# A change to a kernel

A Trainium2 kernel in raw Bass. Each change is traced through the code before it is run; then its result is given, and at the end why.

## The inputs

From the reference program:

~~~python
D_MODEL = 1024
BATCH = 1
SEQ = 512
DEPTH = 1
CHUNK = 64
BAND_PREV = 8
BAND = (BAND_PREV + 1) * CHUNK
REL_CLIP = 256
N_REL = REL_CLIP + CHUNK
W_A = D_MODEL // 2
HEAD_A = 64
H_A = W_A // HEAD_A
W_B = D_MODEL // 2
HEAD_B = 64
H_B = W_B // HEAD_B
DECAY_LORA = 64
A_LORA = 64
GATE_LORA = 128
D_FF = 4 * D_MODEL
ATT_COLS = 3 * W_A
RWKV_COLS = 3 * W_B + DECAY_LORA + A_LORA + GATE_LORA
GATE_COLS = 2 * D_MODEL
IN_COLS = ATT_COLS + RWKV_COLS + GATE_COLS
RMS_EPS = 1e-6
GN_EPS = HEAD_B * 1e-5
NEG_INF = -1e30
DEPTH_2 = 2
N_EVEN = (DEPTH_2 + 1) // 2
N_ODD = DEPTH_2 // 2
MIX_WIDTH = D_MODEL
HALF = MIX_WIDTH // 2
ML_HEADS = 4
ML_HD = HALF // ML_HEADS
ML_CHUNK = 64
FOX_HEADS = 8
FOX_HD = HALF // FOX_HEADS
FOX_QBLOCK = 128
SSM_HEADDIM = 64
SSM_HEADS = HALF // SSM_HEADDIM
SSM_GROUPS = 2
SSM_HPG = SSM_HEADS // SSM_GROUPS
SSM_STATE = 128
SSM_CONV = 4
SSM_CHUNK = 128
SSM_CONV_CH = HALF + 2 * SSM_GROUPS * SSM_STATE
POOL_WINDOWS = (2, 4, 8, 16)
FFN_CONV = 3
def setup_inputs(seed=0):
    out = dict(first_inputs(seed))
    for name, value in second_inputs(seed + 1).items():
        if name != "x":
            out[name + "_2"] = value
    return out
def setup_inputs(seed=0):
    import zlib
    import numpy as np
    out = dict(_drawn_inputs(seed))
    spreads = {}
    factors = {'ev_ml_norm_2': 8.0,
     'od_conv_b_2': 8.0,
     'od_d_skip_2': 8.0,
     'od_ssm_norm_2': 8.0,
     'od_pool_b_2': 8.0,
     'od_pool_scale_2': 2.824,
     'ffn_conv_b_2': 6.562}
    for name, (base, spread) in spreads.items():
        noise = np.random.default_rng([zlib.crc32(name.encode()), seed]).standard_normal(out[name].shape)
        drawn = base * np.exp(spread * noise) if base else spread * noise
        out[name] = __import__('jax').numpy.asarray(drawn.astype(out[name].dtype))
    for name, factor in factors.items():
        out[name] = (out[name] * factor).astype(out[name].dtype)
    return out
~~~

## The kernel

This version passes the check below. Parts that the changes do not touch are left out, as marked.

~~~python
from contextlib import ExitStack
import numpy as np
import concourse.bass as bass
from concourse import mybir
F32 = mybir.dt.float32
F32R = mybir.dt.float32r
BF16 = mybir.dt.bfloat16
I32 = mybir.dt.int32
ALU = mybir.AluOpType
ACT = mybir.ActivationFunctionType
AX_X = mybir.AxisListType.X
P = 128
T = 512
NT = T // P
D = 1024
KD = D // P
HALF = D // 2
KH = HALF // P
HEADS = 8
HD = 64
# ... lines 21 to 27 left out
RMS_EPS = 1e-6
LN_EPS = 1e-5
GN_EPS = HD * 1e-5
# ... lines 31 to 37 left out
SPLIT = 3
# ... lines 39 to 48 left out
def merge_order():
    order = [("gate", 0)]
# ... lines 51 to 55 left out
    at, out = 0, {}
# ... lines 57 to 62 left out
        self.sem, self.base = sem, 0
    def at(self, n):
        return self.base + n
    def close(self, n):
        self.base += n
class Chain:
    def __init__(self, sem):
        self.sem, self.n = sem, 0
# ... lines 71 to 74 left out
    def link(self, eng, ins):
        eng.wait_ge(self.sem, self.mark(ins))
class Weights:
    def __init__(self, raw, split, landed, high_done, low_done, unit_used, source, n_units):
        self.raw, self.split, self.landed, self.source, self.n_units = raw, split, landed, source, n_units
        self.high_done, self.low_done, self.unit_used = high_done, low_done, unit_used
        self.block, self.loaded, self.highs, self.lows, self.used = 0, 0, 0, 0, 0
# ... lines 82 to 88 left out
    def free(self, ins, signal=None, n=0):
        if self.block % UNIT == 0:
# ... lines 91 to 94 left out
            else:
                self.release.append((signal.sem, signal.at(n)))
# ... lines 97 to 105 left out
    def round_high(self, act, scalar, upto=None):
        while self.highs < (self.ahead() if upto is None else min(self.ahead(), upto)):
# ... lines 108 to 111 left out
            scalar.activation(self.split[:, u % SPLIT, 0, :], self.raw[:, u % RING, :],
                              ACT.Copy).then_inc(self.high_done, 1)
            self.highs += 1
    def subtract_low(self, pool, gpsimd, upto=None):
        while self.lows < (self.ahead() if upto is None else min(self.ahead(), upto)):
            u = self.lows
            pool.wait_ge(self.high_done, u + 1)
            gpsimd.tensor_tensor(self.split[:, u % SPLIT, 1, :], self.raw[:, u % RING, :],
                                 self.split[:, u % SPLIT, 0, :].bitcast(F32), ALU.subtract
                                 ).then_inc(self.low_done, 1)
            self.lows += 1
class Before:
    def __init__(self, pe, act, dve, pool, ready, counts):
        self.pe, self.act, self.dve, self.pool, self.ready, self.counts = pe, act, dve, pool, ready, counts
    def close(self):
        for signal, n in self.counts:
            signal.close(n)
def network(nc, x_t, vectors, constants, rel_rev, stream, bias_line, out_t, upto=None):
    n_units = stream.shape[0]
    ctx = ExitStack()
    with ctx:
        def sb(name, shape, dt=F32):
            return ctx.enter_context(nc.sbuf_tensor(name, shape, dt))
# ... lines 135 to 149 left out
        odd_split = split_over("odd_split", 0, KD)
# ... lines 151 to 154 left out
        ones = sb("ones", [P, T])
        col = sb("col", [P, 128])
# ... lines 157 to 161 left out
        def v(name, i=0, n=1, rows=P):
            a = vec_cols[name][0] + i
            return vec[0:rows, a:a + n]
# ... lines 165 to 168 left out
        eps_of = {RMS_EPS: c("eps", 0, 1), LN_EPS: c("eps", 1, 1), GN_EPS: c("eps", 2, 1)}
        one = ones[:, 0:1]
        dve_chain = Chain(sem("dve_chain"))
# ... lines 172 to 177 left out
        tile_ready = Signal(sem("tile_ready"))
        tile_read = Signal(sem("tile_read"))
        act_out = Signal(sem("act_out"))
        act_out2 = Signal(sem("act_out2"))
        dve_out = Signal(sem("dve_out"))
        dve_out2 = Signal(sem("dve_out2"))
        dve_out3 = Signal(sem("dve_out3"))
        high_out = Signal(sem("high_out"))
        low_out = Signal(sem("low_out"))
        pe_out = Signal(sem("pe_out"))
        pe_out2 = Signal(sem("pe_out2"))
        pe_out3 = Signal(sem("pe_out3"))
        dma_out = Signal(sem("dma_out"))
        norm_pe = Signal(sem("norm_pe"))
        norm_act = Signal(sem("norm_act"))
        norm_dve = Signal(sem("norm_dve"))
        norm_pool = Signal(sem("norm_pool"))
        norm_high = Signal(sem("norm_high"))
        norm_low = Signal(sem("norm_low"))
        norm_low2 = Signal(sem("norm_low2"))
        side_pe, side_act, side_dve = Signal(sem("side_pe")), Signal(sem("side_act")), Signal(sem("side_dve"))
        V, S, TE, G = nc.vector, nc.scalar, nc.tensor, nc.gpsimd
        def bank(b, a=0, n=T, rows=slice(0, P)):
            return ps[rows, b, a:a + n]
# ... lines 202 to 205 left out
        def split_product(pe, out, n_k, rhs, signal, n):
            for k in range(n_k):
                high, low = wts.take(pe)
# ... lines 209 to 214 left out
        def first_products(pe, rhs, ready):
            unit = wts.block // UNIT
            for k in range(UNIT):
                ready(pe, k)
                for m in range(2):
                    if k == 0:
                        pe.wait_ge(wts.low_done, unit + m + 1)
                    high, low = (wts.split[:, (unit + m) % SPLIT, h, k * P:(k + 1) * P] for h in range(2))
# ... lines 223 to 230 left out
        def product(pe, n_tiles, n_k, rhs, before=None, beside=None):
# ... lines 232 to 242 left out
        def weight_programs(block, act=True, before=None):
            u0 = wts.lows
            @block.sync
            def _(sp):
                wts.load(sp)
            @block.gpsimd
            def _(pool):
                if before is not None:
                    wts.subtract_low(pool, G, u0 + 1)
                    before.pool(pool)
                wts.subtract_low(pool, G)
            if act:
                @block.scalar
                def _(a):
                    wts.round_high(a, S)
        def of(t):
            return lambda half, k: t[:, half, k, :]
        def nothing(engine):
            pass
        def split_tiles(src, dst):
            def act(a):
                for t in range(KD):
                    S.activation(dst[:, 0, t, :], src(t), ACT.Copy).then_inc(norm_high.sem, 1)
            def dve(d):
                for t in range(KD):
                    d.wait_ge(norm_high.sem, norm_high.at(t + 1))
                    V.tensor_tensor(dst[:, 1, t, :], src(t), dst[:, 0, t, :].bitcast(F32),
                                    ALU.subtract).then_inc(norm_low.sem, 1)
            def ready(pe, t):
# ... lines 272 to 372 stand in the diff
            return lambda t: w[:, a + t, :]
        SQ_SUM, X_SUM, SQ, NEG_MEAN = 46, 47, 48, 45
        LAST_SQ = SQ + (KD - 1) % 2
        FACTOR, MEAN, SUMS = 7, 6, 5
        def factor_pe(pe, squares, n, sums=(), dve_n=1):
            for a, tiles in ((0, sums), (4, squares)):
                for i in range(NT):
                    for j, tile in enumerate(tiles):
                        ins = TE.matmul(bank(SUMS, a + i, 1), tile[:, tok(0, i)], one, start=(j == 0),
                                        stop=(j == len(tiles) - 1))
            ins.then_inc(norm_pe.sem, 1)
            pe.wait_ge(norm_dve.sem, norm_dve.at(dve_n))
            for b, at in ((FACTOR, 8), (MEAN, 4)) if sums else ((FACTOR, 8),):
                for i in range(NT):
# ... lines 387 to 399 stand in the diff
            if centre:
                dve.wait_ge(norm_pe.sem, norm_pe.at(1))
                dve_chain.link(dve, V.tensor_scalar(mean, bank(SUMS, 0, 4), -1.0 / D, None, ALU.mult))
                dve_chain.link(dve, V.tensor_tensor(var, mean, mean, ALU.mult))
                dve_chain.link(dve, V.scalar_tensor_tensor(var, bank(SUMS, 4, 4), 1.0 / D, var, ALU.mult,
                                                           ALU.subtract))
                V.tensor_scalar(var, var, 0.0, None, ALU.max).then_inc(norm_dve.sem, 1)
            dve.wait_ge(norm_act.sem, norm_act.at(n_act))
# ... lines 408 to 411 left out
            ins.then_inc(norm_dve.sem, 1)
# ... lines 413 to 420 left out
        def subtract_low(eng, src, t, sig):
            eng.tensor_tensor(xs[:, 1, t, :], src, xs[:, 0, t, :].bitcast(F32), ALU.subtract).then_inc(sig.sem, 1)
        def ready_split(pe, t):
            pe.wait_ge(norm_low.sem, norm_low.at((t + 1) // 2))
            pe.wait_ge(norm_low2.sem, norm_low2.at(t // 2 + 1))
        def scale_dve(dve, gain, tmp, n_dve, n_pe):
            def low(t):
                dve.wait_ge(norm_high.sem, norm_high.at(t + 1))
                subtract_low(V, w[:, tmp + t, :], t, norm_low)
            dve.wait_ge(norm_pe.sem, norm_pe.at(n_pe))
            for t in range(KD):
                V.scalar_tensor_tensor(w[:, tmp + t, :], xt(t), v(gain, t), bank(FACTOR), ALU.mult,
                                       ALU.mult).then_inc(norm_dve.sem, 1)
# ... lines 434 to 436 left out
        def scale_act(act, tmp, n_dve):
            for t in range(KD):
                act.wait_ge(norm_dve.sem, norm_dve.at(n_dve + t + 1))
                S.activation(xs[:, 0, t, :], w[:, tmp + t, :], ACT.Copy).then_inc(norm_high.sem, 1)
# ... lines 441 to 448 left out
        def first_norm():
            SQS, SUM, TMP = 30, 38, 40
            def pe(p):
                p.wait_ge(con_landed, 16)
                p.wait_ge(norm_act.sem, norm_act.at(KD))
                p.wait_ge(norm_dve.sem, norm_dve.at(1))
                factor_pe(p, (w[:, SUM, :], w[:, SQS + KD - 1, :]), 0, dve_n=2)
            def act(a):
                for t in range(KD):
                    if t % 2 == 0:
                        a.wait_ge(x_landed[t // 2], 16)
                    S.activation(w[:, SQS + t, :], xt(t), ACT.Square).then_inc(norm_act.sem, 1)
                a.wait_ge(con_landed, 16)
                factor_act(a, 1, RMS_EPS)
                wts.round_high(a, S, 2)
                scale_act(a, TMP, 2)
            def dve(d):
                for t in range(1, KD - 1):
                    d.wait_ge(norm_act.sem, norm_act.at(t + 1))
                    ins = V.tensor_tensor(w[:, SUM, :], w[:, SQS if t == 1 else SUM, :], w[:, SQS + t, :], ALU.add)
                    if t < KD - 2:
                        dve_chain.link(d, ins)
                ins.then_inc(norm_dve.sem, 1)
                factor_dve(d, KD + 1)
                d.wait_ge(vec_landed, 16)
                scale_dve(d, "pre_mix_g", TMP, 2, 2)
            return Before(pe=pe, act=act, dve=dve, pool=lambda p: scale_pool(p, TMP), ready=ready_scaled,
                          counts=((norm_pe, 2), (norm_act, KD + 1), (norm_dve, 2 + KD), (norm_high, KD),
                                  (norm_low, KD // 2), (norm_low2, KD // 2)))
        def add_normed(y0, gain):
            def scaled(t):
                return V.scalar_tensor_tensor(w[:, y0 + t, :], w[:, y0 + t, :], v(gain, t), bank(FACTOR), ALU.mult,
                                              ALU.mult)
# ... lines 482 to 484 left out
        def post_mix_pre_ffn():
            SQS, SUM, TMP = 8, 16, 20
            scaled, added = add_normed(0, "post_mix_g")
            def pe(p):
                factor_pe(p, (w[:, SQ_SUM, :], w[:, LAST_SQ, :]), 0)
                p.wait_ge(norm_act.sem, norm_act.at(1 + KD))
                p.wait_ge(norm_pool.sem, norm_pool.at(1))
                factor_pe(p, (w[:, SUM, :], w[:, SQS + KD - 2, :], w[:, SQS + KD - 1, :]), 2, dve_n=KD + 2)
            def act(a):
                factor_act(a, 1, RMS_EPS)
                for t in range(KD):
                    a.wait_ge(norm_dve.sem, norm_dve.at(t + 2))
                    S.activation(w[:, SQS + t, :], xt(t), ACT.Square).then_inc(norm_act.sem, 1)
                factor_act(a, 3, RMS_EPS)
                scale_act(a, TMP, KD + 2)
            def dve(d):
                factor_dve(d, 1)
                d.wait_ge(norm_pe.sem, norm_pe.at(2))
                in_pairs(d, scaled, added)
                factor_dve(d, KD + 2)
                scale_dve(d, "pre_ffn_g", TMP, KD + 2, 4)
# ... lines 506 to 513 left out
            return Before(pe=pe, act=act, dve=dve, pool=pool, ready=ready_scaled,
                          counts=((norm_pe, 4), (norm_act, KD + 2), (norm_dve, 2 * KD + 2), (norm_pool, 1),
                                  (norm_high, KD), (norm_low, KD // 2), (norm_low2, KD // 2)))
        def post_ffn():
            scaled, added = add_normed(36, "post_ffn_g")
            def act(a):
                factor_act(a, 1, RMS_EPS)
                for t in range(KD):
                    a.wait_ge(norm_dve.sem, norm_dve.at(t + 2))
                    S.activation(xs[:, 0, t, :], xt(t), ACT.Copy).then_inc(norm_high.sem, 1)
            def dve(d):
                factor_dve(d, 1)
                d.wait_ge(norm_pe.sem, norm_pe.at(2))
                in_pairs(d, scaled, added)
            def pool(p):
                for t in range(KD):
                    p.wait_ge(norm_high.sem, norm_high.at(t + 1))
                    subtract_low(G, xt(t), t, norm_low)
            return Before(pe=lambda p: factor_pe(p, (w[:, SQ_SUM, :], w[:, LAST_SQ, :]), 0), act=act, dve=dve,
                          pool=pool, ready=lambda p, t: p.wait_ge(norm_low.sem, norm_low.at(t + 1)),
                          counts=((norm_pe, 2), (norm_act, 1), (norm_dve, KD + 1), (norm_high, KD), (norm_low, KD)))
        def layer_norm(name, layer, split=True):
            def pe(p):
                factor_pe(p, (w[:, SQ_SUM, :], w[:, LAST_SQ, :]), 0, sums=(w[:, X_SUM, :], xt(KD - 1)), dve_n=2)
            def act(a):
                factor_act(a, 0, LN_EPS, centre=True, n_dve=1)
                for t in range(KD):
                    g, b = (v(name + part, KD * layer + t) for part in ("_g", "_b"))
                    a.wait_ge(norm_dve.sem, norm_dve.at(t + 3))
                    if split:
                        S.activation(xs[:, 0, t, :], xt(t), ACT.Identity, scale=g, bias=b).then_inc(norm_high.sem, 1)
                    S.activation(xt(t), xt(t), ACT.Identity, scale=g, bias=b).then_inc(norm_act.sem, 1)
            def dve(d):
                factor_dve(d, 1, centre=True)
                d.wait_ge(norm_pe.sem, norm_pe.at(2))
                in_pairs(d, lambda t: V.tensor_tensor(xt(t), xt(t), bank(FACTOR), ALU.mult),
                         lambda t: V.tensor_tensor(xt(t), xt(t), bank(MEAN), ALU.add).then_inc(norm_dve.sem, 1))
            def pool(p):
                for t in range(KD):
                    p.wait_ge(norm_act.sem, norm_act.at(t + 2))
                    p.wait_ge(norm_high.sem, norm_high.at(t + 1))
                    subtract_low(G, xt(t), t, norm_low)
            counts = ((norm_pe, 2), (norm_act, 1 + KD), (norm_dve, 2 + KD))
# ... lines 557 to 562 stand in the diff
                @block.tensor
                def _(pe):
                    for n in range(n_banks):
                        src = jobs[n // 4][0]
                        if n >= 4:
                            pe.wait_ge(tile_read.sem, tile_read.at(n - 3))
                        for t in range(4):
                            ins = TE.transpose(bank(n % 4, t * P, P), w[:, src + t, tok(0, n % 4)], ident)
                        ins.then_inc(tile_ready.sem, 1)
                @block.vector
                def _(dve):
                    for n in range(n_banks):
                        dst = jobs[n // 4][1] + n % 4
                        dve.wait_ge(tile_ready.sem, tile_ready.at(n + 1))
                        if scaled is None:
                            V.tensor_copy(w[:, dst, :], bank(n % 4)).then_inc(tile_read.sem, 1)
                        else:
                            V.tensor_tensor(w[:, dst, :].rearrange("p (h d) -> p h d", d=HD),
                                            bank(n % 4).rearrange("p (h d) -> p h d", d=HD),
                                            scaled(n % 4).unsqueeze(2).to_broadcast([P, HEADS, HD]),
# ... lines 583 to 589 stand in the diff
            left, part = w[0:n, rest, :], w[0:n, rounded, 0:256].bitcast(BF16)
            src = rows
            for k in range(3):
                dve_chain.link(dve, V.tensor_copy(part, src))
                ins = V.tensor_copy(row_parts(tile, j)[32 * k:32 * k + n], part)
                if k < 2:
                    ins = V.tensor_tensor(left, src, part, ALU.subtract)
                dve_chain.link(dve, ins)
                src = left
        def one_hot(hd, n):
            return one_head[0:PARTS, hd:hd + 1].to_broadcast([PARTS, n])
        def attention(kind, q0, k0, vt0, out0, scratch, parts=None, f_cols=None, bias0=None, gate0=None):
# ... lines 602 to 612 left out
            sums, negs, lows = (col[:, a:a + n_items] for a in (64, 96, 48))
# ... lines 614 to 629 left out
            with nc.Block() as block:
# ... lines 631 to 768 left out
                def _(act):
# ... lines 770 to 787 left out
                    def root(i):
                        act.wait_ge(high_out.sem, high_out.at(i + 1))
                        S.activation(col[:, 12:12 + heads], col[:, 8:8 + heads], ACT.Sqrt, scale=1.0 / dim,
                                     bias=eps_of[LN_EPS]).then_inc(side_act.sem, 1)
# ... lines 792 to 821 left out
                def _(sp):
                    for i in range(4):
                        sp.dma_start(x[:, 2 * i:2 * i + 2, :], x_t[2 * i * P:(2 * i + 2) * P].rearrange(
                            "(k p) t -> p k t", p=P)).then_inc(x_landed[i], 16)
                    sp.dma_start(con[:, :], constants).then_inc(con_landed, 16)
                    wts.load(sp, 1)
                    sp.dma_start(vec[:, :], vectors).then_inc(vec_landed, 16)
                    wts.load(sp, RING)
                    sp.dma_start(w[0:HEADS, 0, 0:BAND_BIAS], rel_rev).then_inc(bias_landed, 16)
                @block.vector
                def _(dve):
                    V.memset(ones[:, :], 1.0)
                    V.memset(one_head[:, :], 0.0)
                    V.memset(w[0:HEADS, 1:3, :], 0.0)
        YB, YA = 0, 4
        Q1 = 8
        def stage_qkv():
            line = w[0:HEADS, 1:3, :].rearrange("p a t -> p (a t)")
            before = first_norm()
            with nc.Block() as block:
                @block.tensor
                def _(pe):
                    product(pe, 12, KD, of(xs), before)
                @block.sync
                def _(sp):
                    sp.wait_ge(dve_out.sem, dve_out.at(1))
                    sp.dma_start(bias_line, line[:, 0:DIAG_PAD]).then_inc(dma_out.sem, 16)
                    sp.wait_ge(dma_out.sem, dma_out.at(16))
                    diagonals = bass.AP(bias_line.tensor, bias_line.offset + 1, [[1, P], [DIAG_PAD, HEADS], [1, T]])
                    sp.dma_start(w[:, 20:28, :], diagonals).then_inc(dma_out.sem, 16)
                    wts.load(sp)
                @block.gpsimd
                def _(pool):
                    wts.subtract_low(pool, G, 2)
                    before.pool(pool)
                    wts.subtract_low(pool, G)
                @block.scalar
                def _(act):
                    before.act(act)
                    for m in range(12):
                        wts.round_high(act, S, m + SPLIT)
                        act.wait_ge(tile_ready.sem, tile_ready.at(m + 1))
                        S.activation(w[:, Q1 + m, :], bank(m % 4), ACT.Copy,
                                     scale=HD ** -0.5 if m < 4 else 1.0).then_inc(tile_read.sem, 1)
# ... lines 866 to 1017 left out
                def _(pe):
                    product(pe, 14, KD, of(xs), beside=beside_pe)
                weight_programs(block, act=False)
                @block.scalar
                def _(act):
                    act.wait_ge(dve_out2.sem, dve_out2.at(1))
                    for n in range(14):
                        wts.round_high(act, S, u0 + n + SPLIT)
                        beside_act(act, n)
                        act.wait_ge(tile_ready.sem, tile_ready.at(n + 1))
                        if n >= 2:
                            act.wait_ge(dve_out.sem, dve_out.at(n - 1))
                        S.activation(pads[n % 2][:, 1:T + 1], bank(n % 4), ACT.Copy).then_inc(tile_read.sem, 1)
# ... lines 1031 to 1088 left out
                def _(dve):
                    V.memset(w[:, N4[0]:N4[0] + 4, :], 0.0)
                    V.memset(w[:, N4[1]:N4[1] + 4, :], 0.0)
                    dve_chain.link(dve, V.memset(z, 0.0))
# ... lines 1093 to 1257 left out
        def stage_merge():
            GA, MG = 24, 28
            SQS = 38
            norms = col[:, 64:96]
            by_head = c("same_head")[:, 0::HD]
            order = [(kind, m, j) for kind, m in merge_order() for j in range(2)]
# ... lines 1264 to 1296 left out
            with nc.Block() as block:
                @block.tensor
                def _(pe):
                    norm_mean(pe)
                    for n, (kind, m, j) in enumerate(order):
# ... lines 1302 to 1307 left out
                        src = (KD, of(xs)) if kind == "gate" else (KH, part((4, 0)[j]))
# ... lines 1309 to 1311 left out
                def _(act):
# ... lines 1313 to 1322 left out
                    S.activation(norms, bank(4, 0, 32), ACT.Sqrt, scale=1.0 / HD,
                                 bias=eps_of[GN_EPS]).then_inc(norm_act.sem, 1)
# ... lines 1325 to 1344 left out
                def _(dve):
# ... lines 1346 to 1356 left out
                    dve.wait_ge(norm_act.sem, norm_act.at(5))
                    V.reciprocal(norms, norms).then_inc(norm_dve.sem, 1)
                    normed, bonus = [], []
                    for t in range(4):
                        dve.wait_ge(norm_pe.sem, norm_pe.at(6 + t))
# ... lines 1362 to 1367 left out
                    for t in range(4):
                        dve.wait_ge(dve_chain.sem, bonus[t])
                        V.tensor_tensor(y[t], y[t], w[:, GG + t, :], ALU.mult).then_inc(norm_dve.sem, 1)
                    for t in range(4):
                        low_in(YB + t, 5 + t)
                    for m in range(KD):
                        ga, gb = w[:, GA + 2 * (m % 2), :], w[:, GA + 2 * (m % 2) + 1, :]
                        mg = w[:, MG + m % 2, :]
                        dve.wait_ge(tile_ready.sem, tile_ready.at(number["projection", m, 0]))
                        dve.wait_ge(tile_read.sem, tile_read.at(2 * m + 1))
                        V.tensor_tensor(mg, bank_of("projection", m, 0), ga, ALU.mult).then_inc(dve_out.sem, 1)
                        dve.wait_ge(tile_ready.sem, tile_ready.at(number["projection", m, 1]))
# ... lines 1380 to 1382 left out
                        V.tensor_tensor(mg, mg, gb, ALU.add).then_inc(dve_out.sem, 1)
                        dve.wait_ge(high_out.sem, high_out.at(m + 1))
# ... lines 1385 to 1389 left out
            norm_high.close(KD)
            norm_low.close(KD)
            tile_ready.close(4 * KD)
            tile_read.close(2 * KD)
            dve_out.close(2 * KD)
            high_out.close(KD)
        def stage_linear(n_k, src, mode, out=None, sums=None, before=None):
            centre = sums == "both"
            out = xt if mode == "residual" else out
            block0, u0 = wts.block, wts.highs
            shift = 1 if centre else 0
            def squares_added(k):
                return norm_dve.at(max(k, 1) + shift)
            with nc.Block() as block:
                @block.tensor
                def _(pe):
                    def first_mean(p):
                        p.wait_ge(tile_read.sem, tile_read.at(1))
                        TE.matmul(bank(FACTOR), w[:, NEG_MEAN, 0:P], xt(0), start=True,
                                  stop=True).then_inc(norm_pe.sem, 1)
                    if before is not None:
                        before.pe(pe)
                        first_products(pe, src, before.ready)
                    for m in range(0 if before is None else 2, KD):
# ... lines 1414 to 1417 left out
                        split_product(pe, bank(m % 4), n_k, src, tile_ready, m + 1)
                weight_programs(block, act=False, before=before)
                @block.scalar
                def _(act):
                    if before is not None:
                        wts.round_high(act, S, u0 + 1)
                        before.act(act)
                    for m in range(KD):
                        wts.round_high(act, S, (block0 + (m + 1) * n_k) // UNIT + SPLIT)
                        for t in () if sums is None or m == 0 else (0, 1) if m == 1 else (m,):
                            if centre and t == 0:
                                act.wait_ge(norm_dve.sem, norm_dve.at(1))
                            else:
                                act.wait_ge(tile_read.sem, tile_read.at(t + 1))
                            if t >= 2:
                                act.wait_ge(norm_dve.sem, squares_added(t - 2))
                            S.activation(w[:, SQ + t % 2, :], out(t), ACT.Square).then_inc(norm_act.sem, 1)
                @block.vector
                def _(dve):
                    def add_square(k):
                        dve.wait_ge(norm_act.sem, norm_act.at(k + 1))
                        a = w[:, SQ if k == 1 else SQ_SUM, :]
                        V.tensor_tensor(w[:, SQ_SUM, :], a, w[:, SQ + k % 2, :], ALU.add).then_inc(norm_dve.sem, 1)
                        dve.wait_ge(norm_dve.sem, squares_added(k))
                    if centre:
                        dve_chain.link(dve, V.memset(w[:, NEG_MEAN, 0:P], -1.0 / P))
                    if before is not None:
                        before.dve(dve)
                    for m in range(KD):
                        if centre and m >= 1:
                            dve_chain.link(dve, V.scalar_tensor_tensor(xt(m), xt(m), ALPHA, bank(FACTOR), ALU.mult,
                                                                       ALU.add))
                        if sums is not None and m >= 2:
                            add_square(m - 1)
                        dve.wait_ge(tile_ready.sem, tile_ready.at(m + 1))
                        if mode == "residual" and m == 0:
                            ins = V.scalar_tensor_tensor(xt(m), xt(m), ALPHA, bank(m % 4), ALU.mult, ALU.add)
                        elif mode == "copy":
                            ins = V.tensor_copy(out(m), bank(m % 4))
                        else:
                            ins = V.tensor_tensor(out(m), out(m), bank(m % 4), ALU.add)
                        ins.then_inc(tile_read.sem, 1)
                        if centre and m == 0:
                            dve.wait_ge(norm_pe.sem, norm_pe.at(1))
                            V.tensor_tensor(xt(0), xt(0), bank(FACTOR), ALU.add).then_inc(norm_dve.sem, 1)
                        if centre and 1 <= m < KD - 1:
                            dve.wait_ge(tile_read.sem, tile_read.at(m + 1))
                            if m == 1:
                                dve.wait_ge(norm_dve.sem, norm_dve.at(1))
                            dve_chain.link(dve, V.tensor_tensor(w[:, X_SUM, :], xt(0) if m == 1 else w[:, X_SUM, :],
                                                                xt(m), ALU.add))
            tile_ready.close(KD)
            tile_read.close(KD)
            if sums is not None:
                norm_act.close(KD)
                norm_dve.close(KD - 2 + shift)
            if centre:
                norm_pe.close(1)
            if before is not None:
                before.close()
        def stage_relu2_up(before=None):
# ... lines 1479 to 1481 left out
            with nc.Block() as block:
                @block.tensor
                def _(pe):
                    product(pe, n_tiles, KD, of(xs), before)
                weight_programs(block, act=False, before=before)
                @block.scalar
                def _(act):
                    def high(m):
                        act.wait_ge(dve_out.sem, dve_out.at(m + 1))
                        S.activation(hidden1[:, 0, m, :], w[:, SQ + m % 2, :], ACT.Copy).then_inc(high_out.sem, 1)
# ... lines 1492 to 1494 left out
                    for m in range(n_tiles):
                        wts.round_high(act, S, u0 + m + SPLIT)
                        act.wait_ge(tile_ready.sem, tile_ready.at(m + 1))
# ... lines 1498 to 1502 left out
                def _(dve):
                    if before is not None:
                        before.dve(dve)
                    for m in range(n_tiles):
# ... lines 1507 to 1509 left out
                        dve.wait_ge(high_out.sem, high_out.at(m + 1))
# ... lines 1511 to 1521 left out
        def stage_even_in():
            scale = {0: float(P) ** -0.5, 4: HD ** -0.5}
# ... lines 1524 to 1587 left out
                def _(pe):
                    product(pe, 28, KD, of(xs), before, gates_pe)
                weight_programs(block, act=False, before=before)
                @block.vector
                def _(dve):
                    before.dve(dve)
                    for m in range(28):
                        dve.wait_ge(tile_ready.sem, tile_ready.at(m + 1))
                        V.tensor_scalar(w[:, m, :], bank(m % 4), v("ev_b", m), scale.get(m // 4, 1.0), ALU.add,
                                        ALU.mult).then_inc(tile_read.sem, 1)
                        gates_dve(dve, m)
# ... lines 1599 to 1615 left out
        def stage_conv_ffn_up(layer):
# ... lines 1617 to 1619 left out
            with nc.Block() as block:
                @block.tensor
                def _(pe):
                    product(pe, 2 * FF2, KD, of(xs), before)
# ... lines 1624 to 1628 left out
                def _(act):
# ... lines 1630 to 1637 left out
                    for m in range(2 * FF2):
# ... lines 1639 to 1642 left out
                        S.activation(w[:, y0 + m % 4, :], bank(m % 4), ACT.Identity, scale=taps(m)[2],
                                     bias=v("ffn_b", layer * 44 + (m % 2) * FF2 + m // 2)).then_inc(act_out.sem, 1)
# ... lines 1645 to 1681 left out
        XTK, YS, PO = 16, 20, 24
        def stage_odd_in():
# ... lines 1684 to 1734 left out
            def pool_mean(dve, g):
                win, u = WINDOWS[g], w[:, PL + g, :]
                a, b = w[:, PO + g, :], w[:, 28 + g, :]
                src, s = u, 1
                while s < win:
                    dst = a if src is not a else b
                    V.tensor_copy(dst[:, 0:s], src[:, 0:s])
                    dve_chain.link(dve, V.tensor_tensor(dst[:, s:T], src[:, s:T], src[:, 0:T - s], ALU.add))
                    src, s = dst, 2 * s
# ... lines 1744 to 1751 left out
            with nc.Block() as block:
                @block.tensor
                def _(pe):
                    product(pe, 16, KD, of(xs), before, dt_pe)
                weight_programs(block, act=False, before=before)
                @block.scalar
                def _(act):
                    wts.round_high(act, S, u0 + SPLIT)
                    before.act(act)
                    for n, m in enumerate(ODD_ORDER):
# ... lines 1762 to 1766 left out
                        if m >= 4:
                            act.wait_ge(tile_ready.sem, tile_ready.at(n + 1))
                            S.activation(w[:, m, :], bank(n % 4), ACT.Identity, scale=v("conv_w", 24 + m - 4),
                                         bias=v("conv_b", m - 4)).then_inc(act_out.sem, 1)
# ... lines 1771 to 1809 left out
        def stage_ssd():
# ... lines 1811 to 1814 left out
            with nc.Block() as block:
# ... lines 1816 to 1846 left out
                def _(act):
                    for n, (g, j, hh) in enumerate(items):
                        wd = T - j * P
                        act.wait_ge(tile_ready.sem, tile_ready.at(n + 1))
                        if n >= 2:
                            act.wait_ge(dve_out.sem, dve_out.at(n - 1))
                        S.activation(e[n % 2][:, 0:wd], bank(2 + n % 2, 0, wd), ACT.Exp).then_inc(act_out.sem, 1)
                @block.vector
                def _(dve):
                    for n, (g, j, hh) in enumerate(items):
                        wd = T - j * P
                        dve.wait_ge(act_out.sem, act_out.at(n + 1))
                        if n >= 2:
                            dve.wait_ge(pe_out.sem, pe_out.at(n - 1))
                        V.tensor_tensor(m_[n % 2][:, 0:wd], bank((n // 4) % 2, 0, wd), e[n % 2][:, 0:wd],
                                        ALU.mult).then_inc(dve_out.sem, 1)
                    dve.wait_ge(pe_out.sem, pe_out.at(n_items))
# ... lines 1864 to 1872 left out
        def stage_last():
            last = layer_norm("ln2", 1, split=False)
            with nc.Block() as block:
                @block.tensor
                def _(pe):
                    last.pe(pe)
                @block.scalar
                def _(act):
                    last.act(act)
                @block.vector
                def _(dve):
                    last.dve(dve)
                @block.sync
                def _(sp):
                    for t in range(KD):
                        sp.wait_ge(norm_act.sem, norm_act.at(t + 2))
                        sp.dma_start(out_t[t * P:(t + 1) * P], x[:, t, :]).then_inc(dma_out.sem, 16)
# ... lines 1890 to 1896 stand in the diff
            ("v_tok", lambda: to_token_major([(Q1 + 8, 28)])),
            ("band", lambda: attention("band", Q1, Q1 + 4, 28, YA, range(32, 42), bias0=20)),
            ("rwkv_in", stage_rwkv_in),
            ("rwkv_chunks", stage_rwkv_chunks),
            ("merge", stage_merge),
            ("w_out", lambda: stage_linear(KD, of(merged_split), "copy", wt(0), sums="squares")),
            ("up_a", lambda: stage_relu2_up(post_mix_pre_ffn())),
            ("down_a", lambda: stage_linear(FF1 // 2, of(hidden1), "copy", wt(36))),
# ... lines 1905 to 1908 left out
            ("mlstm", lambda: attention("mlstm", 0, 4, 36, HM, (8, 9, 10, 11, 44, 45, 46), parts=ML_PARTS, gate0=12,
                                        f_cols=lambda i, hd: col[:, 16 + 4 * i + hd:17 + 4 * i + hd])),
            ("forget", lambda: attention("forget", 16, 20, 40, HF2, (4, 5, 6, 7, 8, 9, 10, 11), parts=FORGET_PARTS)),
            ("even_out", lambda: stage_linear(
                KD, of(even_split), "residual", sums="both",
                before=split_tiles(lambda t: w[:, t if t < 4 else HF2 + t - 4, :], even_split))),
            ("ffn_up_0", lambda: stage_conv_ffn_up(0)),
            ("ffn_down_0", lambda: stage_linear(FF2, of(hidden2), "residual", sums="both")),
# ... lines 1917 to 1926 stand in the diff
        ]
        for name, run in steps:
            run()
            if name == upto:
                break
# ... lines 1932 to 1960 left out
        at, k = cols[name]
# ... lines 1962 to 1978 left out
    put("ssm_norm", tiled(a["od_ssm_norm_2"]))
# ... lines 1980 to 2000 left out
        at, k = cols[name]
# ... lines 2002 to 2038 left out
~~~

## The check

Each version is built for the chip and then run in the instruction-level simulator with its race detector on. The run must end, and the outputs must be finite and agree with the reference within bounds. A version can fail by a data race, a semaphore race, a deadlock, NaN or inf, wrong values, a read of memory that it has not written, or a refusal by the build. The simulator fills memory that was never written with NaN and refuses most reads of bytes that still belong to an earlier tile.

## Change 1, to the kernel above

~~~diff
--- before.py
+++ after.py
@@ -272,101 +272,6 @@
                 pe.wait_ge(norm_low.sem, norm_low.at(t + 1))
             return Before(pe=nothing, act=act, dve=dve, pool=nothing, ready=ready,
                           counts=((norm_high, KD), (norm_low, KD)))
-        def norm(src, groups, mean_of, eps, gain, out, sums, centre=False, bias=None, add_to=None, sq0=0,
-                 factor0=None, split=None):
-            n_g = len(groups)
-            order = [(g, t) for g, ts in enumerate(groups) for t in ts]
-            size = len(groups[0])
-            factor0 = sq0 + 8 if factor0 is None else factor0
-            scaled = wt(sq0) if add_to is not None else out
-            final = add_to if add_to is not None else out
-            def subtract(eng, t):
-                return eng.tensor_tensor(split[:, 1, t, :], final(t), split[:, 0, t, :].bitcast(F32), ALU.subtract)
-            with nc.Block() as block:
-                @block.tensor
-                def _(pe):
-                    if centre:
-                        for g, ts in enumerate(groups):
-                            for i, t in enumerate(ts):
-                                ins = TE.matmul(bank(g % 4), sums, src(t), start=(i == 0), stop=(i == size - 1))
-                            ins.then_inc(pe_out.sem, 1)
-                    for g, ts in enumerate(groups):
-                        for i, t in enumerate(ts):
-                            pe.wait_ge(act_out.sem, act_out.at(g * size + i + 1))
-                            ins = TE.matmul(bank(4 + g % 4), sums, w[:, sq0 + g * size + i, :],
-                                            start=(i == 0), stop=(i == size - 1))
-                        ins.then_inc(tile_ready.sem, 1)
-                @block.scalar
-                def _(act):
-                    for n, (g, t) in enumerate(order):
-                        if centre:
-                            act.wait_ge(dve_out.sem, dve_out.at(n + 1))
-                        S.activation(w[:, sq0 + n, :], src(t), ACT.Square).then_inc(act_out.sem, 1)
-                    for g in range(n_g):
-                        act.wait_ge(tile_ready.sem, tile_ready.at(g + 1))
-                        S.activation(w[:, factor0 + g, :], bank(4 + g % 4), ACT.Sqrt, scale=1.0 / mean_of,
-                                     bias=eps_of[eps]).then_inc(act_out2.sem, 1)
-                    for n, (g, t) in enumerate(order):
-                        if add_to is not None and split is not None:
-                            sig = (dve_out3, pe_out2)[t % 2]
-                            act.wait_ge(sig.sem, sig.at(t // 2 + 1))
-                        elif bias is not None or split is not None:
-                            act.wait_ge(dve_out2.sem, dve_out2.at(n + 1))
-                        if split is not None:
-                            S.activation(split[:, 0, t, :], final(t), ACT.Identity,
-                                         bias=0.0 if bias is None else bias(t)).then_inc(high_out.sem, 1)
-                        if bias is not None:
-                            S.activation(out(t), out(t), ACT.Identity, bias=bias(t)).then_inc(act_out2.sem, 1)
-                def wait_halves(eng, n):
-                    eng.wait_ge(high_out.sem, high_out.at(n + 1))
-                    if bias is not None:
-                        eng.wait_ge(act_out2.sem, act_out2.at(n_g + n + 1))
-                @block.vector
-                def _(dve):
-                    if centre:
-                        for g, ts in enumerate(groups):
-                            dve.wait_ge(pe_out.sem, pe_out.at(g + 1))
-                            for t in ts:
-                                V.scalar_tensor_tensor(src(t), bank(g % 4), -1.0 / mean_of, src(t), ALU.mult,
-                                                       ALU.add).then_inc(dve_out.sem, 1)
-                        dve.wait_ge(dve_out.sem, dve_out.at(len(order)))
-                    for g, ts in enumerate(groups):
-                        dve.wait_ge(act_out2.sem, act_out2.at(g + 1))
-                        r = w[:, factor0 + g, :]
-                        dve_chain.link(dve, V.reciprocal(r, r))
-                        for n, t in enumerate(ts):
-                            V.scalar_tensor_tensor(scaled(t), src(t), gain(t), r, ALU.mult,
-                                                   ALU.mult).then_inc(dve_out2.sem, 1)
-                            if add_to is not None and t % 2 == 0:
-                                dve.wait_ge(dve_out2.sem, dve_out2.at(t + 1))
-                                V.tensor_tensor(add_to(t), add_to(t), scaled(t), ALU.add).then_inc(dve_out3.sem, 1)
-                    if split is not None:
-                        for n in range(KD - 3, KD):
-                            wait_halves(dve, n)
-                            subtract(V, n)
-                if add_to is not None or split is not None:
-                    @block.gpsimd
-                    def _(pool):
-                        if add_to is not None:
-                            for t in range(1, KD, 2):
-                                pool.wait_ge(dve_out2.sem, dve_out2.at(t + 1))
-                                G.tensor_tensor(add_to(t), add_to(t), scaled(t), ALU.add).then_inc(pe_out2.sem, 1)
-                        if split is not None:
-                            for n in range(KD - 3):
-                                wait_halves(pool, n)
-                                subtract(G, n)
-            if centre:
-                pe_out.close(n_g)
-                dve_out.close(len(order))
-            act_out.close(len(order))
-            tile_ready.close(n_g)
-            act_out2.close(n_g + (len(order) if bias is not None else 0))
-            dve_out2.close(len(order))
-            if add_to is not None:
-                dve_out3.close(KD // 2)
-                pe_out2.close(KD // 2)
-            if split is not None:
-                high_out.close(KD)
         def xt(t):
             return x[:, t, :]
         def wt(a):
@@ -387,13 +292,13 @@
                     ins = TE.matmul(bank(b, i * P, P), col[:, at + i:at + i + 1].to_broadcast([P, P]), ident,
                                     start=True, stop=True)
             ins.then_inc(norm_pe.sem, 1)
-        def factor_act(act, n_pe, eps, centre=False, n_dve=0):
+        def factor_act(act, n_pe, eps, centre=False, n_dve=0, mean_of=D):
             if centre:
                 act.wait_ge(norm_dve.sem, norm_dve.at(n_dve))
                 S.activation(col[:, 8:12], col[:, 4:8], ACT.Sqrt, bias=eps_of[eps]).then_inc(norm_act.sem, 1)
             else:
                 act.wait_ge(norm_pe.sem, norm_pe.at(n_pe))
-                S.activation(col[:, 8:12], bank(SUMS, 4, 4), ACT.Sqrt, scale=1.0 / D,
+                S.activation(col[:, 8:12], bank(SUMS, 4, 4), ACT.Sqrt, scale=1.0 / mean_of,
                              bias=eps_of[eps]).then_inc(norm_act.sem, 1)
         def factor_dve(dve, n_act, centre=False):
             mean, var, r = col[:, 0:4], col[:, 4:8], col[:, 8:12]
@@ -557,6 +462,41 @@
             return Before(pe=pe, act=act, dve=dve, pool=pool,
                           ready=lambda p, t: p.wait_ge(norm_low.sem, norm_low.at(t + 1)),
                           counts=counts + ((norm_high, KD), (norm_low, KD)) if split else counts)
+        def ssm_norm():
+            SQS = 28
+            dst = odd_split
+            def pe(p):
+                p.wait_ge(norm_act.sem, norm_act.at(4))
+                factor_pe(p, [w[:, SQS + t, :] for t in range(4)], 0)
+            def act(a):
+                def high(t):
+                    S.activation(dst[:, 0, t, :], w[:, YS + t, :], ACT.Copy).then_inc(norm_high.sem, 1)
+                for t in range(4):
+                    S.activation(w[:, SQS + t, :], w[:, YS + t, :], ACT.Square).then_inc(norm_act.sem, 1)
+                for t in range(4, 8):
+                    high(t)
+                factor_act(a, 1, LN_EPS, mean_of=HALF)
+                for t in range(4):
+                    a.wait_ge(norm_dve.sem, norm_dve.at(t + 2))
+                    high(t)
+            def dve(d):
+                def low(t, n):
+                    d.wait_ge(norm_high.sem, norm_high.at(n))
+                    V.tensor_tensor(dst[:, 1, t, :], w[:, YS + t, :], dst[:, 0, t, :].bitcast(F32),
+                                    ALU.subtract).then_inc(norm_low.sem, 1)
+                for t in range(4, 8):
+                    low(t, t - 3)
+                factor_dve(d, 5)
+                d.wait_ge(norm_pe.sem, norm_pe.at(2))
+                for t in range(4):
+                    V.scalar_tensor_tensor(w[:, YS + t, :], w[:, YS + t, :], v("ssm_norm", t), bank(FACTOR), ALU.mult,
+                                           ALU.mult).then_inc(norm_dve.sem, 1)
+                for t in range(4):
+                    low(t, t + 5)
+            def ready(p, t):
+                p.wait_ge(norm_low.sem, norm_low.at(t + 5 if t < 4 else KD))
+            return Before(pe=pe, act=act, dve=dve, pool=nothing, ready=ready,
+                          counts=((norm_pe, 2), (norm_act, 5), (norm_dve, 5), (norm_high, KD), (norm_low, KD)))
         def to_token_major(jobs, scaled=None):
             n_banks = 4 * len(jobs)
             with nc.Block() as block:
@@ -583,7 +523,7 @@
                                             ALU.mult).then_inc(tile_read.sem, 1)
             tile_ready.close(n_banks)
             tile_read.close(n_banks)
-        PARTS = 128
+        PARTS = P
         def row_parts(tile, j):
             return w[0:PARTS, tile, 256 * j:256 * (j + 1)].bitcast(BF16)
         def split_rows(dve, rows, n, tile, j, rest, rounded):
@@ -1890,7 +1830,6 @@
                     sp.wait_ge(dma_out.sem, dma_out.at(16 * KD))
             last.close()
             dma_out.close(16 * KD)
-        all_d = ones[:, 0:P]
         steps = [
             ("inputs", stage_inputs),
             ("qkv", stage_qkv),
@@ -1917,10 +1856,8 @@
             ("odd_in", stage_odd_in),
             ("x_tok", lambda: to_token_major([(XS, XTK)], scaled=lambda i: col[:, 16 + 8 * i:24 + 8 * i])),
             ("ssd", stage_ssd),
-            ("ssm_norm", lambda: norm(wt(YS), [[0, 1, 2, 3]], HALF, LN_EPS, lambda t: v("ssm_norm", t), wt(YS),
-                                      all_d, sq0=28)),
             ("odd_out", lambda: stage_linear(KD, of(odd_split), "residual", sums="both",
-                                             before=split_tiles(wt(YS), odd_split))),
+                                             before=ssm_norm())),
             ("ffn_up_1", lambda: stage_conv_ffn_up(1)),
             ("ffn_down_1", lambda: stage_linear(FF2, of(hidden2), "residual", sums="both")),
             ("last", stage_last),
~~~

### Trace

1. The hunks in order.
 - Hunk 1 deletes `norm(...)`, a block of its own using `pe_out`, `act_out`, `tile_ready`, `act_out2`, `dve_out`, `dve_out2`, `dve_out3`, `pe_out2`, `high_out`.
 - Hunk 2 adds `mean_of=D` to `factor_act` and uses it in `scale=1.0 / mean_of`; it touches `col[:, 8:12]` and PSUM bank 5.
 - Hunk 3 adds `ssm_norm()`: w tiles 20..27 and 28..31, `odd_split`, `col`, banks 5 and 7, and `norm_pe`, `norm_act`, `norm_dve`, `norm_high`, `norm_low`.
 - Hunk 4 sets `PARTS = P`.
 - Hunk 5 deletes `all_d`.
 - Hunk 6 drops the `ssm_norm` step and gives `stage_linear` of `odd_out` the argument `before=ssm_norm()` in place of `split_tiles(...)`.

2. Names and constants. `P = 128`, so `PARTS` keeps its value. The default `mean_of=D` leaves the other `factor_act` calls at 1/1024; the new call has 1/512, matching the old `HALF`. `YS` is assigned after the `def ssm_norm`, but the function runs inside the lambda, after `XTK, YS, PO = 16, 20, 24`. No printed line still calls `norm` or `all_d`; steps 1905 to 1908 are left out and no verdict is placed on them.

3. Do the buffers of `ssm_norm` have writers? `w[:, YS + t, :]` for t = 0..7 is tiles 20..27, the same range as the old `split_tiles(wt(YS), odd_split)`. Squares go to 28..31, as with `sq0=28`. ACT writes all four before `p.wait_ge(norm_act.sem, norm_act.at(4))` lets PE read them. Closed by that wait.

4. The counts inside the prologue, from base 0.
 - ACT: four squares bring `norm_act` to 4. Four `high(4..7)` bring `norm_high` to 4. `factor_act(a, 1, ...)` waits for `norm_pe` 1, then `norm_act` becomes 5.
 - PE: the sums into bank 5 bring `norm_pe` to 1. It waits for `norm_dve` 1, then writes the broadcast into bank 7 and `norm_pe` becomes 2.
 - DVE: `low(4, 1)` to `low(7, 4)` bring `norm_low` to 4. `factor_dve(d, 5)` waits for the square root and brings `norm_dve` to 1. After `norm_pe` 2, the four scalings bring `norm_dve` to 2, 3, 4, 5.
 - ACT then waits `norm_dve.at(t + 2)` = 2, 3, 4, 5 and brings `norm_high` to 5..8; DVE `low(t, t + 5)` brings `norm_low` to 5..8.
 No cycle appears: each wait is for an increment that stands earlier in the other engine's program.

5. Can ACT's read of tile 20 for its square meet DVE's in-place scaling? The scaling follows `norm_pe` 2, which follows `norm_dve` 1, which follows `norm_act` 5, which comes after all squares. Ordered.
 The `ready` waits: k = 0 needs `norm_low` 5, k = 3 needs 8, and k >= 4 needs `KD` = 8. At 5, `low(0)` has completed, at 8 all have. Ordered. In the scaling, DVE has one PSUM input, bank 7, and two tensor inputs in total, which is legal.

6. Do the weight streams deadlock with the longer prologue? ACT does `wts.round_high(act, S, u0 + 1)` and then `before.act(act)`. Pool subtracts one unit, runs `nothing`, then continues. PE runs `before.pe(pe)` before `first_products`, so none of ACT's prologue waits depend on a second weight unit. Once ACT leaves the prologue it enters `for m in range(KD)` with `round_high`, feeding unit + 3 onwards. No deadlock.

7. The host stage shares signals with this prologue. `odd_out` has `sums="both"`, so `centre` is true and `shift` is 1. The stage itself uses `norm_pe.at(1)`, `norm_dve.at(1)`, `norm_act.at(k + 1)` and `squares_added(k)` = `norm_dve.at(max(k, 1) + 1)`. Is the base moved past the prologue's counts before these are formed? `at` returns `self.base + n`, and `before.close()` stands after the whole block, at the end of `stage_linear`. None of the printed prologue functions closes a signal. So the stage's targets are still 1, 2, ... from the same base, whereas the prologue has already taken `norm_pe` to 2, `norm_act` to 5 and `norm_dve` to 5. The old `split_tiles` counted only `norm_high` and `norm_low`, so there was no such sharing.

8. First trip, m = 0. DVE leaves the prologue with `norm_pe` at 2. It waits `tile_ready.at(1)` and runs `V.scalar_tensor_tensor(xt(m), xt(m), ALPHA, bank(m % 4), ...)`, which increments `tile_read`. Then comes `dve.wait_ge(norm_pe.sem, norm_pe.at(1))`, target 1: already met.
 It then runs `V.tensor_tensor(xt(0), xt(0), bank(FACTOR), ALU.add)`, reading bank 7.
 The intended producer is PE's `first_mean`: `p.wait_ge(tile_read.sem, tile_read.at(1))`, then `TE.matmul(bank(FACTOR), w[:, NEG_MEAN, 0:P], xt(0), ...)`, whose increment is the third of `norm_pe`. Its call site is among the lines left out, but the matmul must follow `tile_read` 1.
 Could another wait order the two? The DVE line between them has only the `norm_pe` wait, and the value it asks for was produced by `factor_pe`. Nothing orders DVE's bank 7 read with PE's bank 7 write, in either direction.

9. The same trip also loses two orders on `xt(0)`. DVE's add reads `xt(0)` just written by the preceding DVE instruction; the round trip through PE had provided the wait. The Trainium skill (the VectorE page) says the drain does not make a same-engine read-after-write safe. DVE's add also writes `xt(0)` while PE's mean matmul is reading it. For bank 7 the PSUM page says a TensorE write and a VectorE read in one bank and quadrant at once are a collision, so this conflict counts even apart from the values.

10. Later trips. At m = 1 ACT waits `norm_dve.at(1)` before squaring `xt(0)`; the value is already at least 5, so the square of `xt(0)` is not ordered after DVE's mean correction. At m = 2 DVE's `add_square(1)` waits `norm_act.at(2)`, passed at 5 by the prologue, and reads tiles 48 and 49 while ACT may still write them. ACT's `squares_added(0)` = 2 and `squares_added(1)` = 2 are passed too, so ACT may overwrite a square tile not yet added. `squares_added(3)` = 4 is likewise passed. At the last trip, m = 7, `add_square(6)` asks for `norm_act` 7, but with five from the prologue it is met by the stage's second square. The same confusion runs through the stage.

11. Is it rather a semaphore race? `norm_pe` is incremented only by PE, `norm_act` only by ACT and `norm_dve` only by DVE. Each wait is met by a definite earlier increment of a single engine; the trouble is that it is too early for the data. The end totals agree: `norm_pe` 3 = 1 + 2, `norm_act` 13 = 8 + 5, `norm_dve` 12 = 7 + 5. No later wait is starved, so no hang follows.

12. Weighing. The prologue alone is well ordered. The first fault is in `odd_out` at m = 0, where `norm_pe.at(1)` is satisfied by the prologue and the accesses to bank 7 and `xt(0)` are unordered on every schedule. The square-sum races at m >= 1 come after it. Wrong values would follow, but the race detector meets the unordered accesses first. The forecast is a data race in `odd_out`.

Verdict before the run: it fails with a data race (chance of passing: 3 in 100).

### Result

The version failed with a data race.

~~~text
RaceCondition: Single-core race (core 0)
READ(x) without proper synchronization with prior op WRITE(x) which is DVE instruction #1381, but this READ is only synchronized with DVE instructions through #1380.
Prior Instruction I-16036 : DVE TensorScalarPtr wait:S[tile_ready]>=347 out=[dt.float32@x_set:[[4096, 128], [1, 512]]] in=[dt.float32@x_set:[[4096, 128], [1, 512]], 1.4142135623730951, dt.float32@ps_set:[[4096, 128], [1, 512]]] op0=AluOpType.mult reverse0=False op1=AluOpType.add reverse1=False apply_transpose=False is_tensor_scalar_addr=False is_scalar_tensor_tensor=True is_tensor_tensor_scan=False negate_second_output=False  update:S[tile_read]++1
Current Instruction I-16038 : DVE TensorTensor wait:S[norm_pe]>=24 out=[dt.float32@x_set:[[4096, 128], [1, 512]]] in=[dt.float32@x_set:[[4096, 128], [1, 512]], dt.float32@ps_set+3584:[[4096, 128], [1, 512]]] op=AluOpType.add  update:S[norm_dve]++1
~~~

## Trying a fix

Steps 7 to 9: I-16038 waits for norm_pe 24, which is `norm_pe.at(1)` and already reached by the prologue, so its read of `xt(0)` is unordered after DVE #1381 (I-16036). Every norm target of `stage_linear` must be raised by the prologue's own counts.

~~~diff
--- before.py
+++ after.py
@@ -1339,6 +1339,9 @@
             block0, u0 = wts.block, wts.highs
             shift = 1 if centre else 0
+            def own(signal, n):
+                counts = () if before is None else before.counts
+                return signal.at(n + sum(c for s, c in counts if s is signal))
             def squares_added(k):
-                return norm_dve.at(max(k, 1) + shift)
+                return own(norm_dve, max(k, 1) + shift)
             with nc.Block() as block:
                 @block.tensor
@@ -1367,5 +1370,5 @@
                         for t in () if sums is None or m == 0 else (0, 1) if m == 1 else (m,):
                             if centre and t == 0:
-                                act.wait_ge(norm_dve.sem, norm_dve.at(1))
+                                act.wait_ge(norm_dve.sem, own(norm_dve, 1))
                             else:
                                 act.wait_ge(tile_read.sem, tile_read.at(t + 1))
@@ -1376,5 +1379,5 @@
                 def _(dve):
                     def add_square(k):
-                        dve.wait_ge(norm_act.sem, norm_act.at(k + 1))
+                        dve.wait_ge(norm_act.sem, own(norm_act, k + 1))
                         a = w[:, SQ if k == 1 else SQ_SUM, :]
                         V.tensor_tensor(w[:, SQ_SUM, :], a, w[:, SQ + k % 2, :], ALU.add).then_inc(norm_dve.sem, 1)
@@ -1399,10 +1402,10 @@
                         ins.then_inc(tile_read.sem, 1)
                         if centre and m == 0:
-                            dve.wait_ge(norm_pe.sem, norm_pe.at(1))
+                            dve.wait_ge(norm_pe.sem, own(norm_pe, 1))
                             V.tensor_tensor(xt(0), xt(0), bank(FACTOR), ALU.add).then_inc(norm_dve.sem, 1)
                         if centre and 1 <= m < KD - 1:
                             dve.wait_ge(tile_read.sem, tile_read.at(m + 1))
                             if m == 1:
-                                dve.wait_ge(norm_dve.sem, norm_dve.at(1))
+                                dve.wait_ge(norm_dve.sem, own(norm_dve, 1))
                             dve_chain.link(dve, V.tensor_tensor(w[:, X_SUM, :], xt(0) if m == 1 else w[:, X_SUM, :],
                                                                 xt(m), ALU.add))
~~~

In `odd_out` the targets rise by 2 for `norm_pe`, 5 for `norm_act` and 5 for `norm_dve`, so each wait names the stage's own increment; with `split_tiles` or no prologue the rise is 0. The end totals 3, 13 and 12 cover every raised target, so starvation is unlikely. What remains is a norm wait in the left-out lines of `stage_linear`, or a fault of the prologue hidden so far. Both look less likely than a pass. Chance of passing: 89 in 100.

The patched version passed the check.

The pass confirms that the raised targets restore the order in `odd_out`; the patched version was not run on a chip. The patch cures the fault and keeps the merged prologue. The overlap of the prologue with the weight stream stays, and each wait names its intended increment. No run tested the `norm_act` and `norm_dve` edits alone. The forecast left open what the left-out lines of `stage_linear` hold.

## Why change 1 failed

A wait on a shared count orders data only if its target cannot be met before the intended producer's increment. The VectorE page of the Trainium skill says the drain does not make a same-engine read-after-write safe. Before the change `split_tiles` counted only `norm_high` and `norm_low`, so `norm_pe.at(1)` was the mean's own increment. A chip could be harmed too: the add may read stale `xt(0)` (not run).

The trace in hindsight. The forecast was right. Step 7 decided it: the prologue's increments and the stage's own targets start from one base. Step 9 named the reported pair, the same-engine read of `xt(0)`; step 8's bank 7 conflict is real by the code but is not the pair printed.

One clause of step 10 is false: passing `squares_added` early does not by itself let ACT overwrite a square tile that DVE has yet to read. ACT's square t also waits `tile_read.at(t + 1)`, whose increment stands in DVE's in-order program after `add_square(t - 1)`. The end totals 3, 13 and 12 in step 11 hold, and so does the second square meeting `norm_act` 7 in step 10.

Step 10 left out the m = 1 use of `bank(FACTOR)`. It also left out `norm_dve.at(1)` before the `X_SUM` addition, which passes early too, though there `tile_read.at(m + 1)`, raised by a later DVE instruction, still orders the read of `xt(0)`. Step 8 relied on an unprinted call site, and said so. "Wrong values would follow" in step 12 is not run. The patched version moves the `norm_act` and `norm_dve` targets of step 10 through `own`, so those faults are gone.

To carry over. When a prologue is merged into a block that waits on the same counting semaphores, raise each of the block's targets that counts from the same base by the prologue's increments, or give the block semaphores of its own. Check that no wait on which an order rests can be met before its intended producer runs.
